# A change to a kernel

A Trainium2 kernel in Tile. Each change is traced through the code before it is run; then its result is given, and at the end why.

## The inputs

From the reference program:

~~~python
D_MODEL = 1024
BATCH = 1
SEQ = 512
DEPTH = 2
GRID_W = 64
CTX_LEN = 256
RET_HEADS = 4
RET_QK_DIM = 64
RET_V_DIM = 128
RET_CHUNK = 128
ATT_HEADS = 4
ATT_KV_HEADS = 2
ATT_HEAD_DIM = 128
ATT_BLOCK = 128
ROPE_THETA = 10000.0
POOL_WINDOWS = (2, 4, 8, 16)
POOL_GROUP_DIM = 128
N_BRANCH = 3
BRANCH_WIDTH = 512
FFN_DIM = 3584
N_EXPERTS = 8
TOP_K = 2
NORM_EPS = 1e-6
GN_EPS = 1e-5
RET_QK_WIDTH = RET_HEADS * RET_QK_DIM
RET_WIDTH = RET_HEADS * RET_V_DIM
ATT_Q_WIDTH = ATT_HEADS * ATT_HEAD_DIM
ATT_KV_WIDTH = ATT_KV_HEADS * ATT_HEAD_DIM
POOL_WIDTH = len(POOL_WINDOWS) * POOL_GROUP_DIM
IN_SPLITS = (RET_QK_WIDTH, RET_QK_WIDTH, RET_WIDTH, RET_WIDTH, ATT_Q_WIDTH, ATT_KV_WIDTH, ATT_KV_WIDTH, POOL_WIDTH, N_BRANCH * D_MODEL)
IN_WIDTH = sum(IN_SPLITS)
kernel_name = 'hybrid_retention_gqa_pool_moe_dit'
~~~

The reference program's inputs, by name, type and shape:

~~~text
x: float32 [1, 512, 1024]
c: float32 [1, 1024]
ctx: float32 [1, 256, 1024]
c_ctx: float32 [1024]
w_ada: float32 [2, 1024, 6144]
b_ada: float32 [2, 6144]
norm_mix: float32 [2, 1024]
norm_ffn: float32 [2, 1024]
w_in: float32 [2, 1024, 6144]
ret_decay: float32 [2, 2, 4]
ret_gn: float32 [2, 512]
attn_qn: float32 [2, 128]
attn_kn: float32 [2, 128]
pool_w: float32 [2, 4, 128, 128]
pool_scale: float32 [2, 512]
w_branch: float32 [2, 3, 512, 1024]
w_out: float32 [2, 1024, 1024]
ffn_w1: float32 [1, 1024, 3584]
ffn_w3: float32 [1, 1024, 3584]
ffn_w2: float32 [1, 3584, 1024]
moe_router: float32 [1, 1024, 8]
moe_router_b: float32 [1, 8]
moe_w1: float32 [1, 8, 1024, 3584]
moe_w3: float32 [1, 8, 1024, 3584]
moe_w2: float32 [1, 8, 3584, 1024]
final_norm: float32 [1024]
~~~

## The kernel

This version passes the check below. Parts that the changes do not touch are left out, as marked.

~~~python
import math
from contextlib import ExitStack
import numpy as np
import concourse.bass as bass
import concourse.tile as tile
from concourse import mybir
from concourse.bass import ds
from concourse._compat import with_exitstack
F32 = mybir.dt.float32
F32R = mybir.dt.float32r
BF = mybir.dt.bfloat16
I32 = mybir.dt.int32
U32 = mybir.dt.uint32
AF = mybir.ActivationFunctionType
OP = mybir.AluOpType
AX = mybir.AxisListType
PSUM = bass.MemoryType.PSUM
DRAM = bass.MemoryType.DRAM
D = 1024
L = 512
C = 256
T0 = L + C
KT = D // 128
F = 3584
FT = F // 128
NE = 8
EPS = 1e-6
# ... lines 28 to 33 left out
        self.nc, self.raws, self.raw_bufs = tc.nc, raws, raw_bufs
        self.items, self.halves, self.tiles = [], [], {}
        self.n_dma = self.n_split = self.n_used = 0
        self.pool, self.ahead, self.limit = None, 0, 0
        self.on_pool = ()
# ... lines 39 to 45 left out
    def stage(self, pool, ahead, limit):
        self.pool, self.ahead, self.limit = pool, ahead, limit
# ... lines 48 to 51 left out
    def pump(self, need=0):
        nc = self.nc
        top = min(max(self.n_used + self.ahead, self.n_used + need), self.limit, len(self.halves))
        while True:
            done = self.halves[self.n_split][0] if self.n_split < len(self.halves) else len(self.items)
            while self.n_dma < min(done + self.raw_bufs, len(self.items)):
                src = self.items[self.n_dma]
                t = self.raws[self.n_dma % len(self.raws)].tile([128, 2048], F32, name="raw")
                a = src.shape[1]
                nc.sync.dma_start(t.rearrange("p (a b) -> p a b", a=a), src)
                self.tiles[self.n_dma] = t
                self.n_dma += 1
            if self.n_split >= top:
                return
            i, v, use = self.halves[self.n_split]
            if use is not None:
                self.tiles["s", self.n_split] = use(self.tiles[i])
                self.n_split += 1
                continue
            r = v(self.tiles[i])
            a = r.shape[1]
            hi = self.pool.tile([128, 1024], F32R, name="wh")
            lo = self.pool.tile([128, 1024], F32R, name="wl")
            hv, lv = (z.rearrange("p (a b) -> p a b", a=a) for z in (hi, lo))
            nc.scalar.activation(hv, r, AF.Copy)
            (nc.gpsimd if self.n_split in self.on_pool else nc.vector).tensor_sub(lv, r, hv)
            self.tiles["s", self.n_split] = (hv, lv)
            self.n_split += 1
# ... lines 80 to 95 left out
):
    nc = tc.nc
    V, A, PE, G, SY = nc.vector, nc.scalar, nc.tensor, nc.gpsimd, nc.sync
    consts = ctx.enter_context(tc.tile_pool(name="consts", bufs=1, reuse_waits="tile"))
    rawp = ctx.enter_context(tc.tile_pool(name="rawp", bufs=2, reuse_waits="tile"))
    small = ctx.enter_context(tc.tile_pool(name="small", bufs=2, reuse_waits="tile"))
    vp = ctx.enter_context(tc.tile_pool(name="vecs", bufs=1, reuse_waits="tile"))
    dram = ctx.enter_context(tc.tile_pool(name="dram", bufs=1, space=DRAM, reuse_waits="tile"))
    def dump(name, ap):
        if dbg is not None and name in dbg:
            SY.dma_start(dbg[name], ap)
    ws = Stream(tc, [rawp], 2)
# ... lines 108 to 113 left out
    def ada_sum(li, j, nv):
        acc = {}
        def use(h):
            def fn(raw):
                if h == 0:
                    acc["t"] = st["adap"].tile([128, 2, 512], F32, name="acc")
# ... lines 120 to 140 left out
    for nm, c0, n in (("rq", 0, 2), ("rk", 2, 2), ("rv", 4, 4), ("rg", 8, 4), ("aq", 12, 4),
                      ("ak", 16, 2), ("av", 18, 2), ("u", 20, 4), ("g", 24, 24)):
# ... lines 143 to 145 left out
    ident = consts.tile([128, 128], F32, name="ident")
    lc0 = ExitStack()
    lcp = lc0.enter_context(tc.tile_pool(name="lcp", bufs=1, reuse_waits="tile"))
# ... lines 149 to 152 left out
    V.tensor_scalar(idp1, ident, 1.0, None, op0=OP.add)
    ones1 = consts.tile([128, 1], F32, name="ones1")
# ... lines 155 to 158 left out
    def rsqrt(out_ap, v, n, make=None):
# ... lines 160 to 162 left out
        V.tensor_scalar(s, v.bitcast(I32), 1, None, op0=OP.logical_shift_right)
        s2 = s if make else tl("t", I32)
# ... lines 165 to 170 left out
        for it in range(3):
# ... lines 172 to 178 left out
    def split(hi, lo, src):
        A.activation(hi, src, AF.Copy)
        V.tensor_sub(lo, src, hi)
# ... lines 182 to 192 left out
    st = {}
    later = []
# ... lines 195 to 197 left out
    def nothing():
# ... lines 199 to 203 left out
    AB = vp.tile([128, 2, 2, KT], F32, name="AB")
# ... lines 205 to 208 left out
    def modulation(li, which, norm_row, k0=0, k1=KT):
        for s in range(1 if which and li else 2):
            sh = mod[li][:, s, 24 * which + k0:24 * which + k1]
# ... lines 212 to 214 left out
    def ada_direct(j, raws, mid=None):
# ... lines 216 to 230 left out
    def ada_sum_unit(li, j, nv):
        def fn(hs):
            acc = hs[1]
# ... lines 234 to 245 left out
    class Mixer:
# ... lines 247 to 251 left out
        def proj(self, name, both):
            li = self.li
            def fn(hs):
                (wh, wl), = hs
                chunks = [(0, L), (L, T0)] if both or li == 0 else [(0, L)]
                for c0, c1 in chunks:
                    p = st["mm"].tile([128, 512], F32, name="mm")
                    pv = p[:, :c1 - c0]
# ... lines 260 to 330 left out
            p = st["s2"].tile([128, 2, 512], F32, name="s2")
# ... lines 332 to 343 left out
            p = st["s2"].tile([128, 2, 512], F32, name="s2")
# ... lines 345 to 352 left out
            p = st["s2"].tile([128, 2, 512], F32, name="s2")
# ... lines 354 to 357 left out
            p = st["s2"].tile([128, 2, 512], F32, name="s2")
# ... lines 359 to 361 left out
        def retention(self):
            li, T, mt = self.li, self.T, st["mt"]
            for pr in range(2):
# ... lines 365 to 382 left out
                for h in (2 * pr, 2 * pr + 1):
                    yield from self.wait(f"rv{h}", f"rg{h}")
                    r0 = 64 * (h % 2)
                    rows = slice(r0, r0 + 64)
# ... lines 387 to 415 left out
                    o = st["po"].tile([128, 512], F32, name="po")
                    prev = None
                    def scores(kts, q0, q1):
                        p = st["s2"].tile([128, 2, 512], F32, name="s2")
# ... lines 420 to 425 left out
                        for j, kt in enumerate(kts):
                            if q0 == 0 and kt >= 4:
                                d = dc[:, 128 - 128 * (kt - 4):128 - 128 * (kt - 4) + n]
                            else:
                                kk = kt if kt < 4 else kt - 4
# ... lines 431 to 433 left out
                            sh = mt([128, 512], F32R, "sh")
# ... lines 435 to 438 left out
                    def values(po, kts, s, n, first, last):
                        for j, kt in enumerate(kts):
                            sh, sl = s[j]
# ... lines 442 to 458 left out
                        p = st["s2"].tile([128, 2, 512], F32, name="s2")
# ... lines 460 to 467 left out
                    rb = self.spread(r, T // 128)
# ... lines 469 to 474 left out
        def attention(self):
            li, T, mt = self.li, self.T, st["mt"]
            kT, vt = {}, {}
            for kv in range(2):
# ... lines 479 to 485 left out
                rb = self.spread(self.rstd[f"ak{kv}"], 6)
                t = self.raw.pop(f"ak{kv}")
                V.tensor_mul(t, t, rb)
                hi = mt([128, T0], F32R, "akh")
                lo = mt([128, T0], F32R, "akl")
# ... lines 491 to 493 left out
                for h in (2 * kv, 2 * kv + 1):
# ... lines 495 to 501 left out
                    def probs(t):
# ... lines 503 to 505 left out
                        p = st["s2"].tile([128, 2, 512], F32, name="s2")
                        ts = slice(128 * t, 128 * t + 128)
# ... lines 508 to 512 left out
                        pv = p[:, :n // w, :w]
# ... lines 514 to 531 left out
                        p = st["s2"].tile([128, 2, 512], F32, name="s2")
# ... lines 533 to 592 left out
                p = st["s2"].tile([128, 2, 512], F32, name="s2")
# ... lines 594 to 601 left out
    def xv(k, c0, c1):
        return st["xl"][:, k, c0:c1] if c0 < L else st["xc"][:, k, c0 - L:c1 - L]
# ... lines 604 to 606 left out
    def merge_units(li, m):
        T = m.T
        chunks = m.chunks
        ph = f"merge{li}"
        for b in range(3):
            for mq in range(2):
                ws.add(w_branch[li, b].rearrange("(k p) m -> p k m", p=128)[:, :, 512 * mq:512 * mq + 512], V_BR)
                for hf in range(2):
                    def fn(hs, b=b, mq=mq, hf=hf):
# ... lines 616 to 625 left out
                        for q in range(2):
# ... lines 627 to 629 left out
                            for c0, c1 in chunks:
                                p = st["mm"].tile([128, 512], F32, name="mm")
                                pv = p[:, :c1 - c0]
                                for k in range(4):
                                    w0 = slice(128 * q, 128 * q + 128)
                                    PE.matmul(pv, wh[:, k, w0], yh[k][:, c0:c1], start=(k == 0), stop=False)
                                    PE.matmul(pv, wh[:, k, w0], yl[k][:, c0:c1], start=False, stop=False)
                                    PE.matmul(pv, wl[:, k, w0], yh[k][:, c0:c1], start=False, stop=(k == 3))
                                mixed = st["mixed"]
                                if b == 0:
                                    V.scalar_tensor_tensor(mixed[:, mt, c0:c1], gt[:, c0:c1], 1.0, pv, op0=OP.add, op1=OP.mult)
                                else:
                                    V.scalar_tensor_tensor(gt[:, c0:c1], gt[:, c0:c1], 1.0, pv, op0=OP.add, op1=OP.mult)
                                    (G if b == 1 else V).tensor_add(mixed[:, mt, c0:c1], mixed[:, mt, c0:c1], gt[:, c0:c1])
                            if b == 2:
                                A.activation(st["hh"][:, mt, :T], mixed[:, mt, :T], AF.Copy, scale=0.5)
                                V.scalar_tensor_tensor(st["hl"][:, mt, :T], mixed[:, mt, :T], 0.5, st["hh"][:, mt, :T], op0=OP.mult, op1=OP.subtract)
                    unit(ph, 1, fn)
    def out_units(li, m):
# ... lines 649 to 651 left out
        def part(mt, i):
            c0, c1, s = parts[i]
            wh, wl = kept[mt]
            p = st["mm"].tile([128, 512], F32, name="mm")
            pv = p[:, :c1 - c0]
            for k in range(KT):
                PE.matmul(pv, wh[:, k], st["hh"][:, k, c0:c1], start=(k == 0), stop=False)
                PE.matmul(pv, wh[:, k], st["hl"][:, k, c0:c1], start=False, stop=False)
                PE.matmul(pv, wl[:, k], st["hh"][:, k, c0:c1], start=False, stop=(k == KT - 1))
            xt = xv(mt, c0, c1)
# ... lines 662 to 667 stand in the diff
            for q in range(2):
                def fn(hs, mt=2 * mp + q):
                    kept[mt], = hs
                    part(mt, 0)
                unit(ph, 1, fn)
        def rest(hs):
            st["done"](0)
            for mt in range(KT):
                part(mt, 1)
            st["done"](1)
        unit(ph, 0, rest)
    def square_in(mt, c0, c1):
        if mt == 0:
            if c0 == 0:
                st["ssq"] = st["nrm"].tile([128, T0], F32, name="ssq")
            A.activation(st["ssq"][:, c0:c1], xv(0, c0, c1), AF.Square)
        else:
            q = st["nrm"].tile([128, L], F32, name="nt", bufs=3)[:, :c1 - c0]
            A.activation(q, xv(mt, c0, c1), AF.Square)
            V.tensor_add(st["ssq"][:, c0:c1], st["ssq"][:, c0:c1], q)
    def norm_part(s, wait=1, wait2=1):
        if s:
            later.extend([nothing] * wait + [norm_ctx])
            return
        got = []
        later.extend([nothing] * wait + [lambda: got.append(norm_stat())] + [nothing] * wait2 + [lambda: norm_lat(got[0])])
    def norm_stat():
        n = L // 128
        p = st["mm"].tile([128, 512], F32, name="mm")
        for j in range(n):
            PE.matmul(p[:, j:j + 1], st["ssq"][:, 128 * j:128 * j + 128], ones1, start=True, stop=True)
# ... lines 699 to 703 left out
    def norm_lat(r):
# ... lines 705 to 707 left out
        rb = st["ssq"][:, :L]
        A.activation(rb, p, AF.Copy)
        norm_scale(0, 0, L, rb)
    def wide():
        return st["nrm"].tile([128, L], F32, name="nt", bufs=3)[:, :C]
# ... lines 713 to 720 left out
    def norm_scale(s, c0, c1, p):
        for k in range(KT):
            t = st["nrm"].tile([128, L], F32, name="nt", bufs=3)[:, :c1 - c0]
# ... lines 724 to 726 left out
            sc, sh = AB[:, s, 0, k:k + 1], AB[:, s, 1, k:k + 1]
# ... lines 728 to 734 left out
    def ffn_units():
        def up(f, hs):
# ... lines 737 to 741 left out
            for c0, c1 in ((0, L), (L, T0)):
                ps = []
                for wh, wl in ((ah, al), (bh, bl)):
                    p = st["mm"].tile([128, 512], F32, name="mm")
                    pv = p[:, :c1 - c0]
# ... lines 747 to 757 left out
        def down(g, hs):
# ... lines 759 to 761 left out
            for mt, (s, c0, c1) in jobs:
                p = st["mm"].tile([128, 512], F32, name="mm")
                pv = p[:, :c1 - c0]
# ... lines 765 to 771 left out
                xt = xv(mt, c0, c1)
# ... lines 773 to 800 left out
    limits = {}
# ... lines 802 to 850 left out
    st["hS"] = dram.tile([L, D], F32, name="hS")
    st["acc"] = dram.tile([L + 128, D], F32, name="acc")
    st["lg"] = vp.tile([128, 4, NE], F32, name="lg")
    for li in range(2):
        T = T0 if li == 0 else L
# ... lines 856 to 863 left out
    hpool = hp0.enter_context(tc.tile_pool(name="hpool", bufs=1, reuse_waits="tile"))
# ... lines 865 to 867 left out
    wpool = wp0.enter_context(tc.tile_pool(name="wpool", bufs=4, reuse_waits="tile"))
    st["wpool"] = wpool
    st["adap"] = wp0.enter_context(tc.tile_pool(name="adap", bufs=2, reuse_waits="tile"))
    ws.stage(wpool, 3, limits["mix0"])
    with tc.tile_pool(name="start", bufs=1, reuse_waits="tile") as sp, tc.tile_pool(name="start_ps", bufs=8, space=PSUM, reuse_waits="tile") as mm:
# ... lines 873 to 878 left out
        raws = {}
# ... lines 880 to 882 left out
            r = rawp.tile([128, 2048], F32, name="raw") if (j, h) == (3, 0) else sp.tile([128, 2048], F32, name="araw", bufs=3)
# ... lines 884 to 894 left out
        A.dma_start(rdb, bass.AP(tensor=ret_decay.tensor, offset=ret_decay.offset, ap=[[0, 128], [1, 16]]))
# ... lines 896 to 900 left out
        V.tensor_scalar(scol, scol, 0.5, None, op0=OP.mult)
        ss = sp.tile([128, 6], F32, name="ss")
        xT = sp.tile([128, KT, T0], F32, name="xT0")
        def turn(t):
            junk = sp.tile([128, D], F32, name="junk")
            A.activation(junk, xtok[:, t], AF.Square, accum_out=ss[:, t:t + 1])
            for h in range(2):
                p = mm.tile([128, 512], F32, name="mm")
                pv = p.rearrange("p (k m) -> p k m", k=4)
# ... lines 910 to 934 left out
        rb = []
        u = xtok.rearrange("p a b -> p (a b)").rearrange("p (k t) -> p k t", k=KT)
        def spread_rr():
# ... lines 938 to 942 left out
            for k in range(KT):
                for s, (c0, c1) in enumerate(((0, L), (L, T0))):
                    V.tensor_mul(u[:, k, c0:c1], xT[:, k, c0:c1], rb[s])
        ada_direct(1, [raws[1, h] for h in range(2)], spread_rr)
        ada_sum_unit(0, 2, 2)([None, acc2])
        modulation(0, 0, R_NMIX, 0, 4)
        ws.pump()
        SY.dma_start(st["xsp"], xT)
        SY.dma_start(rope_t, tab[:, :2048].rearrange("p (a b) -> p a b", a=4))
        A.dma_start(ptab, tab[:, 2048:2112].rearrange("p (a b c) -> p a b c", a=4, b=2))
        A.dma_start(g2b, bass.AP(tensor=b_ada.tensor, offset=b_ada[1, 5 * D:6 * D].offset, ap=[[0, 128], [1, D]]))
        A.activation(lg2, rdb, AF.Exp)
        V.tensor_scalar(lgc, lg2, -1.0, None, op0=OP.mult)
        def norm0(k):
            for s, (c0, c1) in enumerate(((0, L), (L, T0))):
                sc, sh = AB[:, s, 0, k:k + 1], AB[:, s, 1, k:k + 1]
                A.activation(st["hh"][:, k, c0:c1], u[:, k, c0:c1], AF.Identity, bias=sh, scale=sc)
                if k % 4 == 3:
                    A.activation(u[:, k, c0:c1], u[:, k, c0:c1], AF.Identity, bias=sh, scale=sc)
                else:
                    V.tensor_scalar(u[:, k, c0:c1], u[:, k, c0:c1], sc, sh, op0=OP.mult, op1=OP.add)
            V.tensor_sub(st["hl"][:, k], u[:, k], st["hh"][:, k])
        for k in range(4):
            norm0(k)
        ada_direct(3, [raws[3, h] for h in range(2)])
        modulation(0, 0, R_NMIX, 4, 8)
        for k in range(4, 8):
            norm0(k)
    def router_setup():
        nrm = st["nrm"]
        rwt = nrm.tile([128, KT, NE], F32, name="rwt")
        A.dma_start(rwt, moe_router[0].rearrange("(k p) e -> p k e", p=128))
# ... lines 975 to 988 stand in the diff
        st["rb"] = nrm.tile([128, NE], F32, name="rb")
        V.tensor_add(st["rb"], rbt, p[:, :NE])
        st["rw"] = nrm.tile([128, KT, NE], F32, name="rw")
        V.tensor_tensor(st["rw"], rwt, AB[:, 0, 0, :, None].to_broadcast([128, KT, NE]), op=OP.mult)
        jp = nrm.tile([128, 128], F32, name="jp")
        G.iota(jp, pattern=[[1, 128]], base=0, channel_multiplier=-1, allow_small_or_imprecise_dtypes=True)
        V.tensor_scalar(upper, jp, 0.0, None, op0=OP.is_gt)
        V.memset(onesb, 1.0)
        G.iota(e8, pattern=[[1, NE]], base=0, channel_multiplier=0, allow_small_or_imprecise_dtypes=True)
        G.iota(slot, pattern=[[1, SL]], base=1, channel_multiplier=0, allow_small_or_imprecise_dtypes=True)
        G.iota(tp[:, 0:1], pattern=[[1, 1]], base=0, channel_multiplier=1, allow_small_or_imprecise_dtypes=True)
        V.tensor_scalar(tp[:, 1:2], tp[:, 0:1], float(L), None, op0=OP.add)
        V.memset(tok, 1.0)
        V.tensor_copy(tok[:, :, 0], tp[:, 0:1].to_broadcast([128, 4]))
# ... lines 1003 to 1005 left out
        zero = nrm.tile([128, D], F32, name="rowx", bufs=2)
        V.memset(zero, 0.0)
        A.dma_start(st["acc"][L:], zero)
    CAP, OVF = 128, 64
    SL = CAP + OVF
    upper = vp.tile([128, 128], BF, name="upper")
    onesb = vp.tile([128, 128], BF, name="onesb")
    e8 = vp.tile([128, NE], F32, name="e8")
    slot = vp.tile([128, SL], F32, name="slot")
    tp = vp.tile([128, 2], F32, name="tp")
# ... lines 1016 to 1057 stand in the diff
        ew = ExitStack()
        rawp2 = ew.enter_context(tc.tile_pool(name="rawp2", bufs=4, reuse_waits="tile"))
# ... lines 1060 to 1072 stand in the diff
        for j in range(2):
            V.tensor_tensor(sel[:, j], idf[:, :, j:j + 1].to_broadcast([128, 4, NE]), e8[:, None, :].to_broadcast([128, 4, NE]), op=OP.is_equal)
        selb = mo.tile([128, 4, NE], BF, name="selb")
        V.tensor_add(selb, sel[:, 0], sel[:, 1])
        rp = bank("tr")
        for t in range(4):
            o = rp[:, NE * t:NE * t + NE]
            for tt in range(t):
                PE.matmul(o, onesb, selb[:, tt], start=(tt == 0), stop=False)
# ... lines 1082 to 1087 stand in the diff
        cnti = mo.tile([128, NE + 1], I32, name="cnti")
        def counts():
# ... lines 1090 to 1096 stand in the diff
            ex = mo.tile([128, 4], F32, name="ex")
            V.tensor_sub(ex, top[:, :, 1], top[:, :, 0])
            A.activation(ex, ex, AF.Exp)
            V.tensor_scalar(wt[:, :, 0], ex, 1.0, None, op0=OP.add)
            V.reciprocal(wt[:, :, 0], wt[:, :, 0])
            V.tensor_mul(wt[:, :, 1], ex, wt[:, :, 0])
            wf = mo.tile([128, 2, 4, NE], F32, name="wf")
            for j in range(2):
                V.tensor_tensor(wf[:, j], sel[:, j], wt[:, :, j:j + 1].to_broadcast([128, 4, NE]), op=OP.mult)
            V.tensor_add(wf[:, 0], wf[:, 0], wf[:, 1])
            V.memset(wts, 0.0)
            for j in range(3):
# ... lines 1109 to 1122 stand in the diff
            for i, (s0, s1) in enumerate(parts):
                m = s1 - s0
                for t in range(4):
                    for q in (0, 2):
                        PE.matmul(p[:m, 6 * i:6 * i + 2], oh[:, t, s0:s1], tok[:, t, q:q + 2], start=(t + q == 0), stop=(t == 3 and q == 2))
            if wv is not None:
# ... lines 1129 to 1143 stand in the diff
                V.scalar_tensor_tensor(ii[:m, 1:2], tp[:m, 1:2], c[:m, 6:7], c[:m, 0:1], op0=OP.mult, op1=OP.add)
            return res if wv is None else (res, take_weights(got, 2, parts))
        def weigh_slots(p, c, step, oh, wv, parts):
            for i, (s0, s1) in enumerate(parts):
                for t in range(4):
                    PE.matmul(p[:s1 - s0, c + step * i:c + step * i + 4], oh[:, t, s0:s1], wv(t), start=(t == 0), stop=(t == 3))
        def take_weights(cs, c, parts):
            got = []
            for i, (s0, s1) in enumerate(parts):
                m = s1 - s0
                w = mx.tile([128, 2], F32, name=f"slw{i}", bufs=2)
                V.tensor_add(w[:m, 0:1], cs[i][:m, c:c + 1], cs[i][:m, c + 1:c + 2])
                V.tensor_add(w[:m, 1:2], w[:m, 0:1], cs[i][:m, c + 2:c + 3])
                got.append(w[:, 1:2])
            return got
        def gather(res):
            out_ = []
            for i, (m, ii) in enumerate(res):
                g = mx.tile([128, D], F32, name=f"gat{i}", tag=("gat", "yo")[i], bufs=1)
                G.indirect_dma_start(out=g[:m], out_offset=None, in_=hS,
                                     in_offset=bass.IndirectOffsetOnAxis(ap=ii[:m, 0:1], axis=0))
                out_.append(g)
            return out_
        def turn_rows(g, m, hi, lo, qs=None):
            w = 4 if m == 128 else 8
            for q in range(KT // w) if qs is None else qs:
                p = bank("tr")
                pv = p[:, :w * m].rearrange("p (k m) -> p k m", k=w)
# ... lines 1172 to 1178 stand in the diff
        def up3(p, W, xh, xl):
            for k in range(KT):
                wh, wl = W[k // 2][0][:, k % 2], W[k // 2][1][:, k % 2]
                PE.matmul(p, xh[:, k], wh, start=(k == 0), stop=False)
                PE.matmul(p, xl[:, k], wh, start=False, stop=False)
                PE.matmul(p, xh[:, k], wl, start=False, stop=(k == KT - 1))
        def turn_g(g, n, hi, lo):
            p = bank("tr")
            pv = p[:, :4 * n].rearrange("p (k m) -> p k m", k=4)
            for j in range(4):
                PE.transpose(pv[:, j], g[:n, 128 * j:128 * j + 128], ident[:n, :n])
            split(hi, lo, pv)
        def down3(y, W, gh, gl, first, last, order=None):
            for j, n in order or [(j, n) for j in range(4) for n in range(2)]:
                wh, wl = W[j]
                s = slice(512 * n, 512 * n + 512)
                PE.matmul(y[:, n], gh[:, j], wh[:, 0, s], start=first and j == 0, stop=False)
                PE.matmul(y[:, n], gl[:, j], wh[:, 0, s], start=False, stop=False)
                PE.matmul(y[:, n], gh[:, j], wl[:, 0, s], start=False, stop=last and j == 3)
        class Expert:
            def __init__(self, e):
                self.e = e
# ... lines 1201 to 1213 stand in the diff
                    turn_rows(self.rows[0], 128, self.xh, self.xl, [0])
                elif i == 3:
                    turn_rows(self.rows[0], 128, self.xh, self.xl, [1])
                else:
                    if e == 0:
                        p, parts = bank("tr"), [(0, 128), (128, SL)]
                        weigh_slots(p, 0, 4, self.oh, lambda t: wts[:, t, e], parts)
                        cs = [mx.tile([128, 8], F32, name=f"slc{i}", bufs=2) for i in range(2)]
                        for i, (s0, s1) in enumerate(parts):
                            V.tensor_copy(cs[i][:s1 - s0, :4], p[:s1 - s0, 4 * i:4 * i + 4])
                        self.w = take_weights(cs, 0, parts)
                    self.xo = mx.tile([128, KT, 128], F32R, name="xo", bufs=1)
                    turn_rows(self.rows[1], OVF, self.xo[:, :, :OVF], self.xo[:, :, OVF:])
        experts = [Expert(e) for e in range(NE)]
        halved = {}
        def fold(p, n):
            t = mx.tile([OVF, 512], F32, name="fold", bufs=1)
            A.activation(t[:, :n], p[OVF:, :n], AF.Copy)
            V.tensor_add(t[:, :n], t[:, :n], p[:OVF, :n])
            return t
        def up2(W, xo, tag):
            p = bank(tag)
# ... lines 1236 to 1241 left out
        def down2(y2, W, go, first, last):
            for j in range(4):
                for n in range(2):
                    for i, w in enumerate(W[j]):
                        PE.matmul(y2[:, n], go[:, j], w[:, 0, 512 * n:512 * n + 512], start=first and j == 0 and i == 0,
                                  stop=last and j == 3 and i == 1)
        def weigh(yo, y, f, s=slice(0, D)):
            V.scalar_tensor_tensor(yo, y, f, g2b[:, s], op0=OP.mult, op1=OP.mult)
        def finish(ex):
            (m, ii), f = ex.slots[0], ex.w[0]
            yo = mx.tile([128, D], F32, name="yo", tag="yo", bufs=1)
            weigh(yo, ex.y.rearrange("p a b -> p (a b)"), f)
            scatter(yo, 128, ii)
        def finish2(ex):
            (m, ii), f = ex.slots[1], ex.w[1]
            yo = mx.tile([OVF, D], F32, name="yo", tag="yo", bufs=1)
            for n in range(2):
                t = fold(ex.y2[:, n], 512)
                s = slice(512 * n, 512 * n + 512)
# ... lines 1261 to 1280 stand in the diff
                ex.y2 = banks("y2")
            down2(ex.y2, W2, go, ch == 0, ch == NCH - 1)
            if ch == NCH - 1:
                finish2(ex)
        def down_prev(W2, gh, gl):
            ex, ch = prev[:2]
            if ch == 0:
                ex.y = banks("y")
            down3(ex.y, W2, gh, gl, ch == 0, ch == NCH - 1)
            if ch == NCH - 1:
                finish(ex)
        def turn_prev():
            gh = mx.tile([128, 4, 128], F32R, name="gth", bufs=1)
            gl = mx.tile([128, 4, 128], F32R, name="gtl", bufs=1)
# ... lines 1295 to 1299 left out
        for e in range(NE):
            ex = experts[e]
            nxt = experts[e + 1] if e + 1 < NE else None
            count = nc.values_load(cnti[0:1, e:e + 1], min_val=0, max_val=L)
            for ch in range(NCH):
                W1 = ws.take(4)
                ws.pump()
                if nxt and ch == 1:
                    nxt.prep(0)
                a = bank("a")
# ... lines 1310 to 1360 left out
        with tc.If(most > SL):
            with tc.For_i(0, NE, 1) as ei:
# ... lines 1363 to 1367 left out
                for base in range(SL, L, 128):
                    with tc.If(ce > base):
                        sl2 = mx.tile([128, 128], F32, name="sl2")
                        V.tensor_scalar(sl2, slot[:, :128], float(base), None, op0=OP.add)
                        oh = slots_a(lambda t: pe_t[:, t:t + 1], sl2, 128)
                        rows = []
# ... lines 1374 to 1378 left out
                        for ch in range(NCH):
                            ps = []
# ... lines 1381 to 1383 left out
                                    r = rawp.tile([128, 2048], F32, name="raw")
# ... lines 1385 to 1402 left out
                                r = rawp.tile([128, 2048], F32, name="raw")
# ... lines 1404 to 1416 left out
            xp = rawp2.tile([128, 2048], F32, name="raw")
# ... lines 1418 to 1420 left out
        fj = rawp2.tile([128, 2048], F32, name="raw")
        fnb, junk = fj[:, :D], fj[:, D:]
        A.dma_start(fnb, bass.AP(tensor=final_norm.tensor, offset=final_norm.offset, ap=[[0, 128], [1, D]]))
        yhl = rawp2.tile([128, 2048], F32R, name="raw")
# ... lines 1425 to 1429 left out
        y2, y = banks("y2"), banks("y")
# ... lines 1431 to 1445 left out
        A.activation(xs[0], xs[0], AF.Copy, scale=rf[:, 0:1])
# ... lines 1447 to 1452 left out
    def mix_phase(li):
        m = mixers[li]
        T = m.T
        with tc.tile_pool(name="mix_mm", bufs=3, space=PSUM, reuse_waits="tile") as mm, tc.tile_pool(name="mix_s2", bufs=2, space=PSUM) as s2, \
                tc.tile_pool(name="mix_po", bufs=1, space=PSUM, reuse_waits="tile") as po:
# ... lines 1458 to 1460 left out
            st["my"] = my.enter_context(tc.tile_pool(name="my", bufs=1, side="right", reuse_waits="tile"))
            with tc.tile_pool(name="mx", bufs=1, side="right", reuse_waits="tile") as mx:
                def mt(shape, dt, name):
                    by = 4 * int(np.prod(shape[1:]))
                    if by <= 64:
                        return small.tile(shape, dt, name=name, bufs=2)
                    if by <= 2048:
                        return mx.tile(shape, dt, name=name, tag="t2", bufs=n2)
# ... lines 1469 to 1473 left out
                ws.stage(st["wpool"], 3, limits[f"mix{li}"])
# ... lines 1475 to 1479 left out
            with tc.tile_pool(name="mg", bufs=1, side="right", reuse_waits="tile") as mg:
                st["mg"] = mg
                st["mixed"] = mg.tile([128, KT, T], F32, name="mixed")
                ws.stage(st["wpool"], 3 + li, limits[f"merge{li}"] + 3 + li)
                run(f"merge{li}")
                for b in range(3):
                    dump(f"y{b}_{li}", st["ysp", li][b])
            my.close()
            if li == 0:
                st["xrc"] = xc = ExitStack()
                st["xc"] = xc.enter_context(tc.tile_pool(name="xc", bufs=1, side="right", reuse_waits="tile")).tile([128, KT, C], F32, name="xc")
                SY.dma_start(st["xc"], st["xsp"][:, :, L:])
                st["nrm"] = xc.enter_context(tc.tile_pool(name="nrm0", bufs=1, side="right", reuse_waits="tile"))
            else:
                st["xrc"].close()
            xr = ExitStack()
            st["xr"] = xr
            st["xl"] = xr.enter_context(tc.tile_pool(name=f"xl{li}", bufs=1, side="right", reuse_waits="tile")).tile([128, KT, L], F32, name="xl")
            SY.dma_start(st["xl"], st["xsp"][:, :, :L])
            if li:
                st["nrm"] = xr.enter_context(tc.tile_pool(name="nrm1", bufs=1, side="right", reuse_waits="tile"))
            with tc.tile_pool(name="wo", bufs=5 - li, side="right", reuse_waits="tile") as wo:
                ws.stage(wo, 5, limits[f"out{li}"])
                if li == 0:
                    modulation(0, 1, R_NFFN)
# ... lines 1505 to 1511 stand in the diff
        return es, [es.enter_context(tc.tile_pool(name=n, bufs=b, reuse_waits="tile")) for n, b in pools]
    mix_phase(0)
    dump("x1l", st["xl"])
    wp0.close()
    wp0, (st["wpool"],) = open_left(("wpool_f", 5))
    ad0, (st["adap"],) = open_left(("adap_f", 2))
    st["accr"] = lambda t: [t[:, 1]] if t is not None else (lambda r: [r[:, 0], r[:, 1]])(st["adap"].tile([128, 2, 512], F32, name="acc"))
    with tc.tile_pool(name="ffn_mm", bufs=8, space=PSUM, reuse_waits="tile") as mm:
        st["mm"] = mm
        ws.stage(st["wpool"], 3, limits["mix1"])
        with tc.tile_pool(name="fp", bufs=1, side="right", reuse_waits="tile") as fp:
            st["fp"] = fp
            def done(s):
# ... lines 1525 to 1527 left out
            st["done"] = done
# ... lines 1529 to 1531 left out
        G.dma_start(st["xsp"], xv(slice(0, KT), 0, L))
        st["xr"].close()
    ad0.close()
    mix_phase(1)
    dump("x3l", st["xl"])
    wp0.close()
    hp0.close()
    lc0.close()
    if dbg is not None and "stop" in dbg:
        st["xr"].close()
# ... lines 1542 to 1546 left out
def tables():
# ... lines 1548 to 1553 left out
    pos = np.arange(L, dtype=f)
# ... lines 1555 to 1568 left out
def kernel(**inputs):
# ... lines 1570 to 1573 left out
    for name in INS + ["tab"]:
        a = tables() if name == "tab" else np.ascontiguousarray(inputs[name])
        arrays[f"in_{name}_dram"] = a
        args.append(nc.dram_tensor(f"in_{name}_dram", a.shape, mybir.dt.from_np(a.dtype), kind="ExternalInput").ap())
    args.append(nc.dram_tensor("out_0_dram", (1, L, D), F32, kind="ExternalOutput").ap())
# ... lines 1579 to 1582 left out
~~~

## The check

Each version is built for the chip and then run in the instruction-level simulator with its race detector on. The run must end, and the outputs must be finite and agree with the reference within bounds. A version can fail by a data race, a semaphore race, a deadlock, NaN or inf, wrong values, a read of memory that it has not written, or a refusal by the build. The simulator fills memory that was never written with NaN and refuses most reads of bytes that still belong to an earlier tile. Tile gives a tile its slot at its first write; tiles of one tag take their slots in the order in which the code first writes them, while other ready work may be reordered; a deadlock over slots is found when the kernel is built.

## Change 1, to the kernel above

~~~diff
--- before.py
+++ after.py
@@ -662,6 +662,13 @@
             V.scalar_tensor_tensor(xt, pv, mod[li][:, s, 16 + mt:17 + mt], xt, op0=OP.mult, op1=OP.add)
             if li == 0:
                 square_in(mt, c0, c1)
+            else:
+                if mt == 0 and c0 == 0:
+                    st["ssq"] = st["nrm"].tile([128, L], F32, name="ssq")
+                q = st["ssq"][:, c0:c1] if mt == 0 else st["nrm"].tile([128, L // 2], F32, name="nt", bufs=2)
+                A.activation(q, xt, AF.Square)
+                if mt:
+                    V.tensor_add(st["ssq"][:, c0:c1], st["ssq"][:, c0:c1], q)
             hook()
         for mp in range(4):
             add_cols(w_out[li], 256 * mp)
@@ -975,14 +982,11 @@
         rbt = nrm.tile([128, NE], F32, name="rbt")
         A.dma_start(rbt, bass.AP(tensor=moe_router_b.tensor, offset=moe_router_b.offset, ap=[[0, 128], [1, NE]]))
         modulation(1, 1, R_NFFN)
-        st["abrow"] = []
-        for w in range(2):
-            p = st["s2"].tile([128, 2, 512], F32, name="s2")
-            for k in range(KT):
-                PE.transpose(p[:, k // 4, (k % 4) * 128:(k % 4) * 128 + 128], AB[:, 0, w, k:k + 1].to_broadcast([128, 128]), ident)
-            r = nrm.tile([128, D], F32, name=f"abrow{w}")
-            A.activation(r.rearrange("p (a b) -> p a b", a=2), p, AF.Copy)
-            st["abrow"].append(r)
+        p = st["s2"].tile([128, 2, 512], F32, name="s2")
+        for k in range(KT):
+            PE.transpose(p[:, k // 4, (k % 4) * 128:(k % 4) * 128 + 128], AB[:, 0, 0, k:k + 1].to_broadcast([128, 128]), ident)
+        st["arow"] = nrm.tile([128, D], F32, name="arow")
+        A.activation(st["arow"].rearrange("p (a b) -> p a b", a=2), p, AF.Copy)
         p = st["mm"].tile([128, 512], F32, name="mm")
         for k in range(KT):
             PE.matmul(p[:, :NE], AB[:, 0, 1, k:k + 1].to_broadcast([128, 128]), rwt[:, k], start=(k == 0), stop=(k == KT - 1))
@@ -1016,42 +1020,37 @@
     tok = vp.tile([128, 4, 4], BF, name="tok")
     top = vp.tile([128, 4, 8], F32, name="top")
     idx = vp.tile([128, 4, 8], U32, name="idx")
-    def router_half(i):
+    def router_half(i, s2, lp, mid=None):
         nrm, lg = st["nrm"], st["lg"]
-        if i == 0:
-            st["lp"] = st["po"].tile([128, 512], F32, name="po")
-        lp = st["lp"]
-        ss = small.tile([128, 2], F32, name="rss")
-        ps, xr = [], []
-        for j in range(2):
-            t = 2 * i + j
-            p = st["s2"].tile([128, 2, 512], F32, name="s2")
+        ts = 2 * i, 2 * i + 1
+        xr = [xv(slice(0, KT), 128 * t, 128 * t + 128) for t in ts]
+        for j, t in enumerate(ts):
             for k in range(KT):
-                PE.transpose(p[:, k // 4, (k % 4) * 128:(k % 4) * 128 + 128], xv(k, 128 * t, 128 * t + 128), ident)
-            junk = nrm.tile([128, D], F32, name="rowh", bufs=2)
-            A.activation(junk.rearrange("p (a b) -> p a b", a=2), p, AF.Square, accum_out=ss[:, j:j + 1])
-            for k in range(KT):
-                PE.matmul(lp[:, NE * t:NE * t + NE], xv(k, 128 * t, 128 * t + 128), st["rw"][:, k], start=(k == 0), stop=(k == KT - 1))
-            ps.append(p)
+                PE.matmul(lp[:, NE * j:NE * j + NE], xr[j][:, k], st["rw"][:, k], start=(k == 0), stop=(k == KT - 1))
+            if j == 0:
+                for jj, tt in enumerate(ts):
+                    PE.matmul(lp[:, 64 + jj:65 + jj], st["ssq"][:, 128 * tt:128 * tt + 128], ones1, start=True, stop=True)
         v = small.tile([128, 2], F32, name="rvar")
-        V.tensor_scalar(v, ss, 1.0 / D, EPS, op0=OP.mult, op1=OP.add)
+        V.tensor_scalar(v, lp[:, 64:66], 1.0 / D, EPS, op0=OP.mult, op1=OP.add)
         r = small.tile([128, 2], F32, name="rrs")
         rsqrt(r, v, 2)
-        hs = [nrm.tile([128, D], F32, name="rowh", bufs=2) for _ in range(2)]
+        ps = []
         for j in range(2):
-            V.tensor_mul(hs[j], ps[j].rearrange("p a b -> p (a b)"), st["abrow"][0])
-        for j in range(2):
-            t = 2 * i + j
-            V.scalar_tensor_tensor(lg[:, t], lp[:, NE * t:NE * t + NE], r[:, j:j + 1], st["rb"], op0=OP.mult, op1=OP.add)
+            ps.append(s2())
+            for k in range(KT):
+                PE.transpose(ps[j][:, k // 4, (k % 4) * 128:(k % 4) * 128 + 128], xr[j][:, k], ident)
+        for j, t in enumerate(ts):
+            V.scalar_tensor_tensor(lg[:, t], lp[:, NE * j:NE * j + NE], r[:, j:j + 1], st["rb"], op0=OP.mult, op1=OP.add)
             V.max(top[:, t], lg[:, t])
             V.max_index(idx[:, t], top[:, t], lg[:, t])
-        for j in range(2):
-            t = 2 * i + j
-            V.scalar_tensor_tensor(hs[j], hs[j], r[:, j:j + 1], st["abrow"][1], op0=OP.mult, op1=OP.add)
-            SY.dma_start(st["hS"][128 * t:128 * t + 128], hs[j])
+        def row(j):
+            h = nrm.tile([128, D], F32, name="rowh", bufs=2)
+            V.scalar_tensor_tensor(h, ps[j].rearrange("p a b -> p (a b)"), r[:, j:j + 1], st["arow"], op0=OP.mult, op1=OP.mult)
+            SY.dma_start(st["hS"][128 * ts[j]:128 * ts[j] + 128], h)
             x_ = nrm.tile([128, D], F32, name="rowx", bufs=2)
             A.activation(x_.rearrange("p (a b) -> p a b", a=2), ps[j], AF.Copy)
-            SY.dma_start(st["acc"][128 * t:128 * t + 128], x_)
+            SY.dma_start(st["acc"][128 * ts[j]:128 * ts[j] + 128], x_)
+        return row
     def moe():
         es = ExitStack()
         mo = es.enter_context(tc.tile_pool(name="mo", bufs=1, reuse_waits="tile"))
@@ -1060,13 +1059,17 @@
         wm = ew.enter_context(tc.tile_pool(name="wm", bufs=13, reuse_waits="tile"))
         pa = es.enter_context(tc.tile_pool(name="pa", bufs=1, space=PSUM, reuse_waits="tile"))
         ws.raws, ws.raw_bufs = [rawp2, rawp2, rawp, rawp, rawp2, rawp2], 6
-        ws.stage(wm, 5, limits["moe"])
-        ws.on_pool = range(ws.n_split, ws.n_split + 6, 2)
+        es.enter_context(tc.manual_schedule())
+        ws.stage(wm, 0, limits["moe"])
+        ws.pump()
         def bank(tag):
             return pa.tile([128, 512], F32, name=tag)
         def banks(tag):
             return pa.tile([128, 2, 512], F32, name=tag)
         hS, acc, lg = st["hS"], st["acc"], st["lg"]
+        ws.ahead = 1
+        ws.pump()
+        row = router_half(1, (lambda it=iter(("y2", "y")): banks(next(it))), bank("z"))
         idf = mo.tile([128, 4, 2], F32, name="idf")
         V.tensor_copy(idf, idx[:, :, 0:2])
         sel = mo.tile([128, 2, 4, NE], F32, name="sel")
@@ -1082,6 +1085,7 @@
             PE.matmul(o, upper, selb[:, t], start=(t == 0), stop=True)
         for t in range(4):
             PE.matmul(rp[:, 4 * NE:5 * NE], onesb, selb[:, t], start=(t == 0), stop=(t == 3))
+        row(0)
         pos = mo.tile([128, 4, NE], F32, name="pos")
         V.scalar_tensor_tensor(pos, rp[:, :4 * NE].rearrange("p (t e) -> p t e", e=NE), 1.0, selb, op0=OP.add, op1=OP.mult)
         cnt = mo.tile([128, NE + 1], F32, name="cnt")
@@ -1090,7 +1094,6 @@
             V.tensor_copy(cnt[:, :NE], rp[:, 4 * NE:5 * NE])
             V.tensor_reduce(cnt[:, NE:], cnt[:, :NE], axis=AX.X, op=OP.max)
             V.tensor_copy(cnti, cnt)
-        counts()
         wts = mo.tile([128, 4, NE, 4], BF, name="wts")
         def weights():
             wt = mo.tile([128, 4, 2], F32, name="wt")
@@ -1109,14 +1112,17 @@
                 V.tensor_copy(wts[:, :, :, j], wf[:, 0])
                 if j < 2:
                     V.tensor_sub(wf[:, 0], wf[:, 0], wts[:, :, :, j])
-        st["xr"].close()
-        mx = ew.enter_context(tc.tile_pool(name="moex", bufs=1, side="right", reuse_waits="tile"))
-        def slots_a(posv, slotv, n):
-            oh = mx.tile([128, 4, SL], BF, name="oh")
+        mx = None
+        def open_mx():
+            nonlocal mx
+            st["xr"].close()
+            mx = ew.enter_context(tc.tile_pool(name="moex", bufs=1, side="right", reuse_waits="tile"))
+        def slots_a(posv, slotv, n, pool=None):
+            oh = (pool or mx).tile([128, 4, SL], BF, name="oh")
             for t in range(4):
                 V.tensor_scalar(oh[:, t, :n], slotv[:, :n], posv(t), None, op0=OP.is_equal)
             return oh
-        def slots_b(oh, n, rows, wv=None):
+        def slots_b(oh, n, rows, wv=None, pool=None):
             p = bank("tr")
             parts = [(0, min(n, 128))] + ([(128, n)] if n > 128 else [])
             res, got = [], []
@@ -1129,15 +1135,17 @@
                 weigh_slots(p, 2, 6, oh, wv, parts)
             for i, (s0, s1) in enumerate(parts):
                 m = s1 - s0
-                c = mx.tile([128, 8], F32, name=f"slc{i}", bufs=2)
+                c = (pool or mx).tile([128, 8], F32, name=f"slc{i}", bufs=1 if pool else 2)
                 w = 2 if wv is None else 6
                 V.tensor_copy(c[:m, :w], p[:m, 6 * i:6 * i + w])
                 got.append(c)
             for i, (s0, s1) in enumerate(parts):
                 m = s1 - s0
-                ii = mx.tile([128, 2], I32, name=f"sli{i}", bufs=2)
+                ii = (pool or mx).tile([128, 2], I32, name=f"sli{i}", bufs=1 if pool else 2)
                 V.tensor_copy(ii[:m, 0:1], got[i][:m, 0:1])
                 res.append((m, ii))
+            if pool:
+                open_mx()
             rows.extend(gather(res))
             for (m, ii), c in zip(res, got):
                 V.tensor_scalar(c[:m, 6:7], c[:m, 1:2], -1.0, 1.0, op0=OP.mult, op1=OP.add)
@@ -1172,7 +1180,11 @@
                 for k in range(w):
                     kk = w * q + k
                     PE.transpose(pv[:, k], g[:m, 128 * kk:128 * kk + 128], ident[:m, :m])
-                split(hi[:, w * q:w * q + w], lo[:, w * q:w * q + w], pv)
+                for k in range(w):
+                    kk = w * q + k
+                    sh = AB[:, 0, 1, kk:kk + 1]
+                    A.activation(hi[:, kk], pv[:, k], AF.Identity, bias=sh)
+                    V.scalar_tensor_tensor(lo[:, kk], pv[:, k], sh, hi[:, kk], op0=OP.add, op1=OP.subtract)
         def scatter(y, m, ii):
             G.indirect_dma_start(out=acc, out_offset=bass.IndirectOffsetOnAxis(ap=ii[:m, 1:2], axis=0),
                                  in_=y[:m], in_offset=None, compute_op=OP.add)
@@ -1201,13 +1213,13 @@
             def prep(self, i):
                 e = self.e
                 if i == 0:
-                    self.oh = slots_a(lambda t: pos[:, t, e:e + 1], slot, SL)
+                    self.oh = slots_a(lambda t: pos[:, t, e:e + 1], slot, SL, None if e else st["nrm"])
                 elif i == 1:
                     self.rows = []
                     if e:
                         self.slots, self.w = slots_b(self.oh, SL, self.rows, lambda t: wts[:, t, e])
                     else:
-                        self.slots = slots_b(self.oh, SL, self.rows)
+                        self.slots = slots_b(self.oh, SL, self.rows, None, mo)
                 elif i == 2:
                     self.xh = mx.tile([128, KT, 128], F32R, name="xh", bufs=2)
                     self.xl = mx.tile([128, KT, 128], F32R, name="xl", bufs=2)
@@ -1261,20 +1273,23 @@
                 V.scalar_tensor_tensor(yo[:, s], t, f[:m], g2b[:m, s], op0=OP.mult, op1=OP.mult)
             scatter(yo, m, ii)
         for i in range(5):
-            experts[0].prep(i)
-            if i == 1:
-                weights()
-                ws.pump()
             if i == 4:
                 ws.ahead = 13
                 ws.pump()
                 ws.ahead = 5
+            experts[0].prep(i)
+            if i == 0:
+                row(1)
+            if i == 1:
+                counts()
+                weights()
+                ws.ahead = 5
+                ws.pump()
         def turn_ovf(g2):
             go = mx.tile([128, 4, 128], F32R, name="go", tag="go", bufs=1)
             turn_g(g2, OVF, go[:, :, :OVF], go[:, :, OVF:])
             return go
         prev = None
-        es.enter_context(tc.manual_schedule())
         def down_ovf(W2, go):
             ex, ch = prev[:2]
             if ch == 0:
@@ -1505,7 +1520,11 @@
                     st["done"] = lambda i: norm_part(i, *((1, 1), (0, 0))[i])
                 else:
                     later.extend([nothing] * 3 + [router_setup])
-                    st["done"] = lambda i: later.extend([nothing, lambda: router_half(0)]) if i == 0 else router_half(1)
+                    def half0():
+                        row = router_half(0, lambda: st["s2"].tile([128, 2, 512], F32, name="s2"), st["po"].tile([128, 512], F32, name="po"))
+                        row(0)
+                        row(1)
+                    st["done"] = lambda i: later.extend([nothing, half0]) if i == 0 else None
                 run(f"out{li}")
     def open_left(*pools):
         es = ExitStack()
~~~

### Trace

1. Hunks in order.
- `part` (li=1): adds squares into `st["ssq"]` [128,512] and tag "nt" [128,256] bufs=2, both in `nrm1`.
- `router_setup`: one row `arow` replaces the two `abrow` rows, using one "s2" tile.
- `router_half`: takes `s2` and `lp`; sums of squares go to `lp[:, 64:66]`; returns `row`.
- `moe` head: `manual_schedule` is entered early, pumps change, `router_half(1, ...)` runs on banks "z", "y2", "y".
- `row(0)` is placed after the rank matmuls, and the immediate `counts()` is removed.
- `st["xr"].close()` moves into `open_mx`; `slots_a` and `slots_b` take a pool.
- `turn_rows`: the bias is added after the transpose, one k at a time.
- `Expert.prep` for e=0: `oh` in `st["nrm"]`, `slc`/`sli` in `mo`.
- Prep loop: `row(1)` after prep(0); `counts()` and `weights()` after prep(1); the old `manual_schedule` line goes.
- `mix_phase`: `half0` runs the first router half, and `done(1)` does nothing.

2. Sums of squares. For mt=0, c0=0, `st["ssq"]` is allocated and `A.activation(q, xt, AF.Square)` writes its columns c0:c1. For mt=1 a "nt" tile receives the square and `V.tensor_add` folds it in; mt=7 does the same. In `rest`, `part(0, 1)` writes the second range directly, since `q` is a slice of `ssq`. Is anything read unwritten? `half0` reads ssq columns 0 to 255 after eight `part(mt, 0)`; the second router half reads 256 to 511 after `run("out1")`. The definition of `parts` is left out, but a "nt" width of L//2 matches two halves of 256. No unwritten read shows.

3. Groups in `lp`. For j=0, eight matmuls accumulate into columns 0:8, then two single matmuls with start=True write columns 64 and 65, then j=1 accumulates into 8:16. Could a start flag break an open group? The Trainium skill's PSUM page says `first_mm` clears the bank's written bits but leaves the data. Each group has ended before the next starts, so finished sums survive.

4. Operands of the router. `V.tensor_scalar(v, lp[:, 64:66], ...)` has one PSUM input. `V.scalar_tensor_tensor(h, ps[j]..., r, st["arow"], ...)` has one PSUM tensor, an SBUF scalar and an SBUF tensor. The new `lo` in `turn_rows` reads `pv[:, k]` in PSUM, the scalar `sh`, and SBUF `hi`. All are within the one-PSUM-input rule. GpSimd touches no PSUM here.

5. Algebra. `hS` now holds x·r·a, without the shift; `turn_rows` adds `AB[:, 0, 1, kk]` per partition after transposing, where the partition is the model index. hi is Identity(pv+sh), lo is (pv+sh)-hi. This equals the old row x·r·a+b transposed. An empty slot would now see b instead of its old row, but its weight is a sum over no tokens. Values are not the concern.

6. Banks "y2" and "y". The iterator gives ps[0]=y2 and ps[1]=y. `row(0)` reads y2, `row(1)` reads y after prep(0), and the expert tiles of those tags are first written in later loops. Both readers are traced earlier, so these releases can happen.

7. Bank "tr". `pa` has bufs=1, so tag "tr" has one slot. `rp = bank("tr")` is written by the rank matmuls: columns 0:32 hold ranks and 32:40 hold totals. Its readers are `V.scalar_tensor_tensor(pos, rp[:, :4 * NE]...)` and, inside `counts`, `V.tensor_copy(cnt[:, :NE], rp[:, 4 * NE:5 * NE])`. Before the change `counts()` ran at once, so both readers preceded any other "tr" tile.

8. Does `counts()` still precede the next "tr" tile? The loop now goes, for i=0: `experts[0].prep(0)`, which only builds `oh`, then `row(1)`. For i=1: `experts[0].prep(1)` first, which calls `slots_b`, whose first line is `p = bank("tr")`; only after it returns does `counts()` run. So the second "tr" tile is written while one reader of the first is still to come.

9. Follow the waits at i=1. PE: `PE.matmul(p[:m, 6 * i:6 * i + 2], oh...)` is the first write of the new tile; it needs the slot, hence the release of `rp`, which depends on all accessors, the copy in `counts` included. Vector: `V.tensor_copy(c[:m, :w], p[:m, ...])` in `slots_b` waits for those matmuls, and the copy out of `rp` stands behind it in code order. The matmul waits for the copy, the copy stands behind a Vector instruction that waits for the matmul: a cycle.

10. Could the copy be moved ahead? It needs only `rp`, so a reordering scheduler might hoist it. But `es.enter_context(tc.manual_schedule())` now stands at the head of `moe`, before this code; it formerly came after the prep loop. By its name it keeps the written order; its definition is not printed. In that order the cycle cannot be avoided.

11. `oh` of expert 0. It is taken from `st["nrm"]` and read by the matmuls in prep(1), before `open_mx` closes `st["xr"]` and with it `nrm1`. Is that its last read? No: at i=4, `weigh_slots(p, 0, 4, self.oh, ...)` reads it again, after `moex` was opened over the same side and the gathers and `xh`, `xl` were written. If a tile written in between overlaps its 1536 bytes, that write waits for a PE read queued behind transposes of the gathered rows, another cycle. The exact placement cannot be formed from the printed lines.

12. `slc`/`sli` for e=0 are in `mo` and outlive the close. `gather` and `scatter` read `ii` from there, and prep(4) makes its own `cs` in `mx` after it is open. `row(1)` uses `nrm` before the close. These close.

13. Weighing. The first fault met is the late `counts()`: the one slot of "tr" is asked for again by prep(1) while `rp` still has a later reader, in fixed order. The reuse of `oh` after its pool closes comes later and depends on layout. The forecast is a deadlock over the "tr" slot, likely found while building.

Verdict before the run: it deadlocks (chance of passing: 5 in 100).

### Result

The version deadlocked.

~~~text
DeadlockException: Deadlock detected!
Tile raw_18228 (needed by I-18229, InstDMACopy from kernel.py::61) is waiting for a slot of tag 'raw' (without tag= or offset=, a tile's tag is its name) of pool 'rawp' (bufs=2); all of that tag's slots are held by raw_17636, raw_17704.
Tile tr_18350 (needed by I-18351, InstMatmult from kernel.py::1133) is waiting for a slot of tag 'tr' (without tag= or offset=, a tile's tag is its name) of pool 'pa' (bufs=1); all of that tag's slots are held by tr_18313.
If the tiles on a line above must be live at the same time, raise bufs= for their tag or give some of them another tag.
  line 1598, in kernel: with tile.TileContext(nc) as tc:
~~~

## Trying a fix

Steps 8 and 9: `tr_18313` is `rp`, kept by the late `counts()`; `tr_18350` is `slots_b`'s tile. `raw_18228`'s holders likely await splits stuck in that cycle. `counts()` must precede `prep(1)`. Step 11's late read of `oh` needs a copy in `moex`.

~~~diff
--- before.py
+++ after.py
@@ -1229,4 +1229,5 @@
                 else:
                     if e == 0:
+                        self.oh = slots_a(lambda t: pos[:, t, e:e + 1], slot, SL)
                         p, parts = bank("tr"), [(0, 128), (128, SL)]
                         weigh_slots(p, 0, 4, self.oh, lambda t: wts[:, t, e], parts)
@@ -1281,6 +1282,6 @@
             if i == 0:
                 row(1)
+                counts()
             if i == 1:
-                counts()
                 weights()
                 ws.ahead = 5
~~~

Both readers of `rp` now precede `slots_b`'s matmuls, so the one "tr" slot can be released, and the splits that free the two `rawp` tiles can follow. The masks rebuilt in prep(4) use the "oh" slot that later experts need anyway, so no space is added, and nothing reads the closed pool. The main risk is a second cycle: the stores of `hS` stand behind the blocked raw load on the sync queue. Chance of passing: 72 in 100.

The patched version passed the check.

The run confirms that `counts()` before prep(1) ends the "tr" cycle, and that the `rawp` wait goes with it, the order of loads unchanged; the patched version was not run on a chip. The patch cures the fault. It gives up the delay of `counts()` past the first gathers and builds expert 0's masks twice. The rebuilding of `oh` was never tested alone, so its need is not proven. That the raw tiles' holders awaited splits was a guess partly at left-out lines.

## Why change 1 failed

The rule, from the code and the message: a slot is freed only after its tile's last accessor, and a kept order cannot bring that accessor forward past an instruction that waits for the next tile. Before the change `counts()` ran at once, so both readers of `rp` came before any later "tr" tile.

The `rawp` wait needed no cure of its own: a load at the head of its queue shows in the message while the splits that free its slot are likely behind the stuck Vector queue.

On a chip. The build stops while the instructions are being ordered, so no program exists and nothing reaches a chip.

The trace in hindsight. Steps 7 to 10 decided it, and hold. Step 10 rested on the name `manual_schedule`, whose definition is left out; the result fits it.

Step 5 is false in "An empty slot would now see b instead of its old row": a slot without a token sums to 0, so `ii` is 0 and row 0 of `hS` is gathered. With the bias added that is the same row as before.

The `rawp` wait was not traced at all, though `ws.stage(wm, 0, ...)` and the pump were in the diff. The patched version passed with those lines as they were.

Step 11's doubt over expert 0's `oh` stays unsettled: the build stopped at "tr", and the patched version rebuilds the masks before that late read.

To carry over. When a reader is moved later or a fixed order starts earlier, check for each tag whose slots may all be held, a bufs=1 tag above all, that no accessor of the tile to be released stands, on its own queue or through other waits, behind something that waits for the next tile. Check likewise which pool each prefetched load will take and when its holders are released.
